# A change to a kernel

A Trainium2 kernel in raw Bass. Each change is traced through the code before it is run; then its result is given, and at the end why.

## The inputs

From the reference program:

~~~python
D_MODEL = 1024
BATCH = 1
SEQ = 256
DEPTH = 1
D_FF = 2816
PLE_DIM = 256
HG_HEADS = 4
HG_KDIM = 128
HG_VDIM = 128
HG_FDIM = HG_HEADS * HG_KDIM
HG_WIDTH = HG_HEADS * HG_VDIM
CHUNK = 64
MLA_HEADS = 4
Q_LORA = 256
KV_LORA = 128
NOPE_DIM = 128
ROPE_DIM = 64
V_DIM = 128
QK_DIM = NOPE_DIM + ROPE_DIM
MLA_WIDTH = MLA_HEADS * V_DIM
QBLOCK = 128
ROPE_THETA = 10000.0
MIX_WIDTH = HG_WIDTH + MLA_WIDTH
IN_SIZES = (HG_FDIM, HG_FDIM, HG_WIDTH, HG_WIDTH, Q_LORA, KV_LORA, ROPE_DIM)
IN_WIDTH = sum(IN_SIZES)
EPS = 1e-6
POOL_GROUPS = 4
POOL_WINDOWS = (2, 4, 8, 16)
POOL_GROUP_W = 128
POOL_W = POOL_GROUPS * POOL_GROUP_W
POOL_OUT_GROUP_W = D_MODEL // POOL_GROUPS
ATTN_HEADS = 16
HEAD_DIM = 64
ATTN_W = ATTN_HEADS * HEAD_DIM
Q_BLOCK = 128
N_BRANCH = 2
IN_W = POOL_W + 3 * ATTN_W + ATTN_HEADS + N_BRANCH * D_MODEL
PEER_HEADS = 8
N_KEYS = 128
N_EXPERTS = N_KEYS * N_KEYS
PEER_HALF = 128
PEER_KEY_DIM = 2 * PEER_HALF
PEER_TOPK = 16
TOK_CHUNK = 128
N_MOD = 6
def setup_inputs(seed=0):
    out = dict(first_inputs(seed))
    for name, value in second_inputs(seed + 1).items():
        if name != "x":
            out[name + "_2"] = value
    return out
def setup_inputs(seed=0):
    import zlib
    import numpy as np
    out = dict(_drawn_inputs(seed))
    spreads = {}
    factors = {'ln_ffn1': 4.16,
     'ln_mix': 2.889,
     'hg_out_norm': 4.942,
     'q_a_norm': 8.0,
     'kv_a_norm': 7.815,
     'ln_ffn2': 5.098,
     'ln_ple': 64.0,
     'norm1_g_2': 4.739,
     'pool_scale_2': 6.008,
     'norm2_g_2': 31.832,
     'final_g_2': 7.905}
    for name, (base, spread) in spreads.items():
        noise = np.random.default_rng([zlib.crc32(name.encode()), seed]).standard_normal(out[name].shape)
        drawn = base * np.exp(spread * noise) if base else spread * noise
        out[name] = __import__('jax').numpy.asarray(drawn.astype(out[name].dtype))
    for name, factor in factors.items():
        out[name] = (out[name] * factor).astype(out[name].dtype)
    return out
~~~

## The kernel

This version passes the check below. Parts that the changes do not touch are left out, as marked.

~~~python
from contextlib import ExitStack
import numpy as np
import concourse.bass as bass
from concourse import mybir
P = 128
T = 256
TB = T // P
D = 1024
C = D // P
FF = 2816
FC = FF // P
FB = FF // T
HH = 4
ROPE = 64
QK = 128 + ROPE
AH = 16
AD = 64
# ... lines 18 to 21 left out
SLOT = C * T
TILE = SLOT // 2
RAW = 2
TILES = 4
BANKS = 4
# ... lines 27 to 33 left out
FEW = 4
DIAGS = 8
UNITS = PH * TB
ARENA = 18608
# ... lines 38 to 52 left out
S_PLE = S_DOWN2 + C
S_IN2 = S_PLE + 4
N_IN2 = 22
S_OUT2 = S_IN2 + N_IN2
S_PQ = S_OUT2 + 4
S_END = S_PQ + PH
DOWN_SLOTS = C * FC // (2 * C)
def weight_slot(n):
    return n + (DOWN_SLOTS - C) * ((n >= S_IN) + (n >= S_PLE))
W_END = weight_slot(S_END)
def tiles_after(n):
    for first in (S_DOWN1, S_DOWN2):
        if first <= n < first + C:
            return 2 * weight_slot(first) + -(-FC * (n - first + 1) // C)
# ... lines 67 to 73 stand in the diff
    return tile % 2 == 0 and not busy
def low_part(tile):
    mine = on_vector(tile)
# ... lines 77 to 95 left out
LOOPED = 2
# ... lines 97 to 102 left out
    at, out = 0, {}
# ... lines 104 to 107 left out
VEC, N_VEC = columns([("ffn1", C), ("mix", C), ("ffn2", C), ("ple", C), ("final1", C), ("norm1", C),
                      ("norm2", C), ("pool_scale", C), ("hg_norm", HH), ("q_a", 2), ("kv_a", 1),
                      ("lb", 2 * HH), ("b_mod", 6 * C), ("b_f", 1)])
CON, N_CON = columns([("ident", P), ("swap", ROPE), ("causal", 2 * P), ("iota", TK), ("inv_freq", 1),
# ... lines 112 to 118 stand in the diff
    def __call__(self, ins, apart=False):
        self.n += 1
        ins.then_inc(self.sem, 1)
        self.eng.wait_ge(self.sem, self.turn + self.n)
# ... lines 123 to 131 left out
def program(nc, a, out):
    with ExitStack() as ctx:
        sems = {}
        def S(name):
            if name not in sems:
                sems[name] = ctx.enter_context(nc.semaphore(name))
            return sems[name]
        def sb(name, shape, dt=F32):
            return ctx.enter_context(nc.sbuf_tensor(name, shape, dt))
        ps = ctx.enter_context(nc.psum_tensor("ps", [P, 8, 512], F32))
# ... lines 142 to 148 stand in the diff
        lev_mask = sb("lev_mask", [P, LEVELS + 1, P], I32)
        inv_count = sb("inv_count", [P, 4, T])
        h = sb("h", [P, C, T])
        sq = sb("sq", [P, C, T])
        ones = sb("ones", [P, P])
        zeros = sb("zeros", [P, P])
        pT = sb("pT", [P, 2, T])
        eps = sb("eps", [P, 2])
        mod = sb("mod", [P, 6 * C])
        coef = sb("coef", [P, 4 * C])
# ... lines 159 to 161 left out
        with nc.sbuf_tensor("rows_s", [P, 2 * D], F32) as rows_s:
            pass
        wf = sb("wf", [P, C, 96])
        std = sb("std", [P, 2, T])
        cos = sb("cos", [ROPE, T])
        rstd = sb("rstd", [P, 2, T])
        rinv = sb("rinv", [P, 2 * TB])
        with nc.sbuf_tensor("rows_w", [P, 4, 2 * D], F32) as rows_w:
            pass
        whi = sb("whi", [P, TILES, TILE], F32R)
        wlo = sb("wlo", [P, TILES, TILE], F32R)
        with nc.sbuf_tensor("rows_x", [P, 2, 2 * D], F32) as rows_x:
            pass
        nh = sb("nh", [P, C, T], F32R)
        nl = sb("nl", [P, C, T], F32R)
        with nc.sbuf_tensor("arena", [P, ARENA], F32) as arena:
# ... lines 178 to 187 left out
        def heads(ap, n):
            return ap.rearrange("p (h t) -> p h t", h=n)
        def V(name, j=0, n=1):
            lo = VEC[name][0] + j
            return vec[:, lo:lo + n]
        def K(name, rows=P):
            lo, hi = CON[name]
            return con[0:rows, lo:hi]
        ident = K("ident")
# ... lines 197 to 229 left out
        at = 0
# ... lines 231 to 238 left out
        qT = heads(e["qT"], 4)
        h2 = e["h2"].rearrange("p (b n) -> p b n", b=TB)
        gtrow, fgrow = small[:, PH * 512:PH * 512 + D], e["qT"]
        gtb = inv_count[:, :, :].rearrange("p g t -> p (g t)").rearrange("p (c t) -> p c t", c=C)
        rows_a = heads(e["rows"], 6)
        out_rows = h[:, :, :].rearrange("p c t -> p (c t)").rearrange("p (b n) -> p b n", b=TB)
        scores = small[:, 0:PH * 512].rearrange("p (h b n) -> p h b n", h=PH, b=TB)
# ... lines 246 to 251 stand in the diff
            hd = i % 4
            return pr[:, hd * P:(hd + 1) * P] if i < 4 else pr[:, 512 + hd * T:512 + (hd + 1) * T]
        def blocks(ap):
            return ap.rearrange("p (k n) -> p k n", k=C)
# ... lines 256 to 270 left out
        def unit(j):
            def at(slot, first, size):
                return e["few"][:, slot * 96 + first:slot * 96 + first + size]
            ring, chosen, weighing = j % FEW, j if j < FEW else 0, min(j, LOOPED)
            return {"expo": at(ring, 0, 16), "total": at(ring, 16, 1), "less": at(chosen, 17, 1),
                    "inv": at(weighing, 18, 1), "dots": at(weighing, 32, 16), "act": at(weighing, 48, 16),
                    "w": at(weighing, 64, 16), "index": at(ring, 80, 16).bitcast(U32),
                    "vals": e["vals"][:, chosen * 64:(chosen + 1) * 64]}
        def turn_of_ring(j, first, size):
            return e["few"][:, bass.ds((j & (FEW - 1)) * 96 + first, size)]
        block = ctx.enter_context(nc.Block())
# ... lines 282 to 289 stand in the diff
                return src[at, :, :] if isinstance(at, int) else src[bass.ds(at, 1), :, :].rearrange("a p n -> p (a n)")
            def load(slot, turn=0):
                r, src = slot % RAW, row(a["w"], turn + slot)
                if slot >= RAW:
                    for t in range(2):
                        name, n = low_part(2 * (slot - RAW) + t)
# ... lines 296 to 298 left out
                sp.dma_start(ring[:, r, :], src).then_inc(S(f"landed{r}"), 16)
# ... lines 300 to 305 left out
            def load_later(i):
                if i in (0, 2, 4):
                    at = slice(i * N_SMALL // 6, (i + 2) * N_SMALL // 6)
                    sp.dma_start(small[:, at], a["small"][:, at]).then_inc(S("small_landed"), 16)
# ... lines 310 to 345 left out
            sp.wait_ge(S("tiles_done"), tiles_after(S_OUT))
# ... lines 347 to 358 left out
            sp.wait_ge(S("low_x"), 7 * C)
# ... lines 360 to 368 left out
            sp.dma_start(out[P:T, 512:D], out_rows[:, 1, 512:D]).then_inc(S("stored"), 16)
            sp.wait_ge(S("stored"), 16 * 3)
        @block.tensor
        def _(pe):
            mm = nc.tensor.matmul
            def bank(n, turn=0):
                if n >= BANKS:
                    pe.wait_ge(S("banks_freed"), turn + (n - BANKS + 1))
                return n % BANKS
# ... lines 378 to 384 stand in the diff
                    tile = 2 * weight_slot(n) + t
                    hi, lo = split_tile(tile, turn)
                    to = pair(r)[:, t, :]
                    for k in range(C):
                        if split_at is not None and t == 0:
                            pe.wait_ge(S("high_x"), split_at * C + k + 1)
                        mm(to, hi[:, k, :], nh[:, k, :], start=(k == 0), stop=False)
                        mm(to, lo[:, k, :], nh[:, k, :], start=False, stop=False)
                    for k in range(C):
                        if split_at is not None and t == 0:
                            pe.wait_ge(S("low_x"), split_at * C + k + 1)
                        last = mm(to, hi[:, k, :], nl[:, k, :], start=False, stop=(k == C - 1))
                    last.then_inc(S("tiles_done"), 1)
                    if between and t == 0:
                        between()
            def tokens(n):
# ... lines 401 to 405 left out
                hi, lo = (w[:, at:at + 2, :].rearrange("p t (k n) -> p t k n", k=C) for w in (whi, wlo))
                for b in range(TB):
                    for k in range(C):
                        cols = slice(b * P, (b + 1) * P)
# ... lines 410 to 414 left out
            def keep_busy(n, bank):
                for _ in range(n):
                    mm(ps[:, bank, 3 * P:4 * P], ones[:, :], ones[:, :], start=True, stop=True, skip_group_check=True)
# ... lines 418 to 426 left out
            def square_sum(m, c):
                if c == 0 and m in ADDED:
                    pe.wait_ge(S("squares_added"), ADDED.index(m) + 1)
                else:
                    pe.wait_ge(S("squared"), m * C + c + 1)
                if c == 0 and m:
                    pe.wait_ge(S("std_ready"), m)
# ... lines 434 to 436 left out
                if c == C - 1:
                    last.then_inc(S("sum_ready"), 1)
            def spread(m):
                pe.wait_ge(S("root_inverted"), m + 1)
# ... lines 441 to 443 left out
                last.then_inc(S("spread"), 1)
            def swiglu(n, blocks_before, m, split_at):
# ... lines 446 to 455 left out
                for j in range(C):
                    r = bank(first + j)
                    to = ps[:, r, 0:T]
                    for k in range(FC):
# ... lines 460 to 463 left out
                        if at % C == 0:
                            hi, lo = split_tile(tile)
# ... lines 466 to 477 left out
            def plain_spread():
                pe.wait_ge(S("plain_inverted"), 1)
                for b in range(TB):
                    last = nc.tensor.transpose(ps[:, 7, T + b * P:T + (b + 1) * P],
                                               rinv[:, TB + b:TB + b + 1].to_broadcast([P, P]), ident)
                last.then_inc(S("plain_spread"), 1)
# ... lines 484 to 490 stand in the diff
                        for c in (2 * j - 2, 2 * j - 1):
                            square_sum(m, c)
                if m in ADDED:
# ... lines 494 to 505 stand in the diff
                if n >= 1:
                    pe.wait_ge(S("probsT_copied"), n)
# ... lines 508 to 512 left out
            def turn_probs(n, at):
                probs = at["pr"]
                pe.wait_ge(S("probs_scaled"), 2 * n + 1)
                for hd in range(4):
                    cols = slice(hd * P, (hd + 1) * P)
# ... lines 518 to 540 left out
            def level(n, q, k):
                pe.wait_ge(S("level_operands"), n + 1)
                if n == 0:
                    pe.wait_ge(S("std_ready"), 2)
# ... lines 545 to 556 left out
            def latent_sums():
# ... lines 558 to 561 left out
                mm(to[:, 1, :], ones[:, :], csq[:, 2, :], start=True, stop=True).then_inc(S("latent_ready"), 1)
# ... lines 563 to 644 left out
            for hd in range(HH):
                to = ps[:, hd // 2, (hd % 2) * T:(hd % 2 + 1) * T]
                cols = slice(hd * P, (hd + 1) * P)
# ... lines 648 to 660 left out
            def mla_value(hd):
                to = ps[:, 5 + hd // 2, (hd % 2) * T:(hd % 2 + 1) * T]
                pt = m["prT"]
                cols = slice(hd * P, (hd + 1) * P)
# ... lines 665 to 683 left out
            def forget():
                pe.wait_ge(S("shifted"), C)
# ... lines 686 to 703 left out
            def fa_value(group):
                def value(hd):
# ... lines 706 to 708 left out
                    pt, cols = s["prT"], slice(head * AD, (head + 1) * AD)
# ... lines 710 to 718 left out
            def fa_values(group):
                if group == 0:
                    pe.wait_ge(S("banks_freed"), S_IN2 + 12)
                values(group + 1, fa_value(group))
            def pool_product(g):
# ... lines 724 to 733 left out
                last.then_inc(S("pool_ready"), 1)
            slot = S_IN2 + 12
            pe.wait_ge(S("decay_rows"), 4)
            pe.wait_ge(S("banks_freed"), S_IN2 + 8)
# ... lines 738 to 760 left out
            features(slot + 8, halves=(1,))
            pool_product(1)
            fa_turn(3)
            features(slot + 9, halves=(0,))
            pool_product(2)
            features(slot + 9, halves=(1,))
# ... lines 767 to 774 stand in the diff
                    pe.wait_ge(S(f"landed{slot % RAW}"), 16 * (slot // RAW + 1))
                else:
                    pe.wait_ge(S(f"query_landed{hd}"), 16)
                raw = buffer(query_home(hd))
                return [blocks(raw[:, t * TILE:(t + 1) * TILE]) for t in range(2)]
            def first_scores(b):
                pe.wait_ge(S("queries_copied"), b + 1)
                if b == 0:
                    pe.wait_ge(S("keys_landed"), 16)
                for p in range(2):
# ... lines 785 to 803 stand in the diff
                for t in range(2):
                    for k in range(C):
                        last = mm(pair(r)[:, t, :], w[t][:, k, :], sq[:, k, :], start=(k == 0), stop=(k == C - 1))
                    if t == 0:
                        between()
                last.then_inc(S("queried"), 1)
# ... lines 810 to 818 left out
            def turn_around(src, n):
# ... lines 820 to 822 left out
                elif turned == 1:
                    pe.wait_ge(S("banks_freed"), S_PQ + 1)
# ... lines 825 to 832 left out
            def turn_residual():
                pe.wait_ge(S("banks_freed"), S_END)
# ... lines 835 to 839 left out
            def weigh(acc, j, k, rows, first=False):
                pe.wait_ge(S("diagonals"), j * TK + (k + 1))
                half = mm(ps[:, acc, :], diagonal(k), rows[:, D:D + 512], start=first, stop=False,
                          skip_group_check=True)
                if k == TK - 1:
                    half.then_inc(S("half_weighed"), 1)
                mm(ps[:, acc + 1, :], diagonal(k), rows[:, D + 512:2 * D], start=first, stop=False,
                   skip_group_check=True).then_inc(S("weighed"), 1)
            def weigh_unit(acc, j, opens=False):
# ... lines 849 to 855 stand in the diff
                    if n == 27:
                        key_scores(PH - 1)
                if step == "query" and n == 1:
                    query(1, lambda: first_scores(1))
                    for part in range(2):
                        turn_around(sq, part)
                    pe.wait_ge(S("gate_columns"), 1)
# ... lines 863 to 877 left out
        def _(act):
# ... lines 879 to 886 left out
            def square(m, c):
                if m == 0:
                    act.wait_ge(S(f"x_landed{c // (C // 2)}"), 16)
                else:
                    n = {1: S_DOWN1, 2: S_OUT, 3: S_DOWN2, 4: S_PLE, 5: S_OUT2}[m] + (c if m in (1, 3) else c // 2)
                    if m != 4:
                        product(n)
                    act.wait_ge(S("banks_freed"), n + 1)
                if m:
                    act.wait_ge(S("sum_ready"), m)
                fn(sq[:, c, :], h[:, c, :], ACT.Square).then_inc(S("squared"), 1)
            def load_root():
                fn(std[:, 1, 4:5], eps[:, 0:1], ACT.Sqrt)
            def root(m):
# ... lines 901 to 926 stand in the diff
                while tile < min(n, 2 * weight_slot(S_PQ)):
                    high(tile, turn)
                    tile += 1
            def product(n, turn=0):
                highs(tiles_after(n) + TILES, turn)
                act.wait_ge(S("tiles_done"), turn * 2 + tiles_after(n))
            def high_x(c, x=sq):
                fn(nh[:, c, :], x[:, c, :], ACT.Copy).then_inc(S("high_x"), 1)
# ... lines 935 to 950 left out
            def sines():
                act.wait_ge(S("angle"), 1)
                own(fn(sin[:, :], ang[:, 0, :], ACT.Sin))
                fn(cos[:, :], ang[:, 0, :], ACT.Sin, scale=0.5).then_inc(S("sines"), 1)
            def gate(n, b, before, turn=0):
# ... lines 956 to 958 left out
                fn(silu[:, :, :], pair(n % BANKS), ACT.Silu).then_inc(S("silu_ready"), 1)
                product(n + 1, turn)
                act.wait_ge(S("banks_freed"), turn + n + 2)
                fn(gh[:, 2 * b:2 * b + 2, :] if isinstance(b, int) else gh[:, bass.ds(b * 2, 2), :],
                   silu[:, :, :], ACT.Copy).then_inc(S("high_gu"), 1)
# ... lines 964 to 985 left out
            def copied(slot, *ins):
                ins[-1].then_inc(S("banks_freed"), 1)
            act.wait_ge(S("banks_freed"), S_IN)
# ... lines 989 to 997 left out
            act.wait_ge(S("banks_freed"), S_IN + 5)
            fn(csq[:, 0:2, :], cq[:, 0:2, :], ACT.Square).then_inc(S("latent_squared"), 1)
# ... lines 1000 to 1002 left out
            fn(csq[:, 2, :], cq[:, 2, :], ACT.Square).then_inc(S("latent_squared"), 1)
# ... lines 1004 to 1014 left out
            fn(std[:, 1, :], ps[:, 6, T:2 * T], ACT.Sqrt, bias=eps[:, 0:1], scale=1.0 / P).then_inc(S("latent_copied"), 1)
# ... lines 1016 to 1029 left out
            def ple_out(j, bank):
                act.wait_ge(S("ple_ready"), j + 1)
                fn(ple[:, 2 * j:2 * j + 2, :], pair(bank), ACT.Copy).then_inc(S("ple_copied"), 1)
# ... lines 1033 to 1037 left out
            fn(m["o"], ps[:, 0:2, :].rearrange("p b n -> p (b n)"), ACT.Copy).then_inc(S("hg_copied"), 1)
            act.wait_ge(S("hg_sums"), 1)
            fn(ostd[:, :, :].rearrange("p h t -> p (h t)"), ps[:, 2:4, :].rearrange("p b n -> p (b n)"), ACT.Sqrt,
               bias=eps[:, 0:1], scale=1.0 / P).then_inc(S("hg_std"), 1)
            def exponentials(n, at):
                for i in range(8):
                    x = prob_columns(at["pr"], i)
                    act.wait_ge(S("logits"), 8 * n + i + 1)
                    ins = fn(x, x, ACT.Exp, scale=-1.0, bias=at["st"][:, i:i + 1], accum_out=at["st"][:, 8 + i:9 + i])
                    if i % 4 == 3:
                        ins.then_inc(S("probs_exp"), 1)
            def turned_probs(n, prT):
# ... lines 1050 to 1052 left out
                fn(prT, ps[:, 5:8, :].rearrange("p b n -> p (b n)"), ACT.Copy).then_inc(S("probsT_copied"), 1)
# ... lines 1054 to 1075 left out
            for j in range(4):
# ... lines 1077 to 1079 left out
                fn(silu[:, :, :], pair((S_PLE + j) % BANKS), ACT.Sigmoid).then_inc(S("ple_gate"), 1)
                if j < 3:
                    highs(before + TILES)
                else:
                    load_root()
                square(4, 2 * j)
                square(4, 2 * j + 1)
# ... lines 1087 to 1093 stand in the diff
                for j in range(4):
                    product(base + j)
                    src = pair((base + j) % BANKS)
                    fn(dst[0:AD, 4 * j:4 * j + 4:2, :], src[0:AD, :, :], ACT.Copy)
                    copied(base + j, fn(dst[AD:P, 4 * j + 1:4 * j + 4:2, :], src[AD:P, :, :], ACT.Copy))
                    if base == S_IN2 and j == 2:
                        act.wait_ge(S("decay_abs"), 1)
                        own(fn(fl[0:96, 1, :], fl[0:96, 1, :], ACT.Exp))
                        fn(fl[0:96, 1, :], fl[0:96, 1, :], ACT.Ln, bias=1.0).then_inc(S("decay_log"), 1)
# ... lines 1103 to 1131 left out
            highs(first + 43)
            exponentials(4, s)
            in2_out(7)
            in2_out(8)
            turned_probs(4, s["prT"])
            in2_out(9)
# ... lines 1138 to 1149 stand in the diff
                act.wait_ge(S("chosen"), j + 1)
                fn(u["expo"], u["vals"][:, 32:48], ACT.Exp, bias=u["less"], accum_out=u["total"]
                   ).then_inc(S("gates_exp"), 1)
            def turned_out(to):
                nonlocal turned
# ... lines 1155 to 1164 stand in the diff
                act.wait_ge(S("queried"), hd + 2)
                if hd >= 2:
                    act.wait_ge(S("key_scores"), hd)
                fn(qT[:, hd % 2 * 2:hd % 2 * 2 + 2, :], pair((S_PQ + hd) % BANKS), ACT.Copy
                   ).then_inc(S("queries_copied"), 1)
            def scores_out(hd):
                act.wait_ge(S("key_scores"), hd + 2)
                fn(scores[:, hd, :, :].rearrange("p b n -> p (b n)"), ps[:, (S_PQ + hd) % BANKS, :], ACT.Copy
                   ).then_inc(S("banks_freed"), 1)
            def activate(j, q, first, size):
# ... lines 1175 to 1179 left out
                for k in range(first, first + size):
# ... lines 1181 to 1183 left out
                    fn(diagonal(g), ident, ACT.Copy, scale=u["w"][:, k:k + 1]).then_inc(S("diagonals"), 1)
            def finish(b):
                if b == 1:
                    fn(lb[:, 7, 3:4], eps[:, 0:1], ACT.Sqrt)
                for x in range(2):
                    at = slice(x * 512, (x + 1) * 512)
                    act.wait_ge(S("summed"), 2 * b + x + 1)
                    fn(squares[:, 2 * x:2 * x + 2, :], out_rows[:, b, at].rearrange("p (k n) -> p k n", k=2), ACT.Square,
                       accum_out=lb[:, 4 + b, x:x + 1]
                       ).then_inc(S("squares_summed"), 1)
                act.wait_ge(S("squares_summed"), 2 * b + 2)
# ... lines 1195 to 1203 stand in the diff
            for n in range(2):
                turned_out(gtrow[:, n * 512:(n + 1) * 512])
            scores_out(1)
# ... lines 1207 to 1245 left out
            fn(out_rows[:, 1, 0:512], e["junk"][:, 0:512], ACT.Copy, scale=lb[:, 7, 1:2]).then_inc(S("second_ready"), 1)
# ... lines 1247 to 1249 left out
        def _(dve):
            v = nc.vector
            own = Chain(dve, S("dve_own"), S("dve_waited"))
            def cols(ap, n):
                return ap.unsqueeze(2).to_broadcast([ap.shape[0], ap.shape[1], n])
            def over(ap, n):
                return ap.unsqueeze(1).to_broadcast([ap.shape[0], n, ap.shape[1]])
            def inverse_std(m):
                dve.wait_ge(S("std_ready"), m + 1)
                v.reciprocal(rinv[:, 0:TB], std[:, 0, 0:TB]).then_inc(S("root_inverted"), 1)
            def scaled(m, gain, to, sem):
                dve.wait_ge(S("spread"), m + 1)
                for c in range(C):
                    v.scalar_tensor_tensor(to[:, c, :], h[:, c, :], gain[:, c:c + 1], ps[:, 4, T:2 * T], ALU.mult,
                                           ALU.mult).then_inc(S(sem), 1)
            def norm(m, gain, to, sem):
                inverse_std(m)
                scaled(m, gain, to, sem)
            tile = 0
            def lows(n, turn=0):
                nonlocal tile
                while tile < min(n, 2 * weight_slot(S_PQ)):
                    if on_vector(tile):
                        low(v, dve, tile, turn).then_inc(S("low_dve"), 1)
                    tile += 1
            def product(n, turn=0):
                lows(tiles_after(n) + TILES, turn)
                dve.wait_ge(S("tiles_done"), turn * 2 + tiles_after(n))
            def low_x(at, x=sq):
                for c in range(C):
                    dve.wait_ge(S("high_x"), at * C + c + 1)
                    v.tensor_tensor(nl[:, c, :], x[:, c, :], nh[:, c, :].bitcast(F32), ALU.subtract
                                    ).then_inc(S("low_x"), 1)
            def low_shifted(at, first):
                for c in range(C):
                    dve.wait_ge(S("high_x"), at * C + c + 1)
                    v.scalar_tensor_tensor(nl[:, c, :], sq[:, c, :], mod[:, first + c:first + c + 1],
                                           nh[:, c, :].bitcast(F32), ALU.add, ALU.subtract).then_inc(S("low_x"), 1)
# ... lines 1288 to 1293 left out
            def angles(part):
                if part == 0:
                    rows = V("lb", 0, 2 * HH).rearrange("p (r h) -> p r h", r=2)
                    own(v.tensor_tensor(lb[:, 4, :], rows[:, 0, :], rows[:, 1, :], ALU.max))
                    v.tensor_tensor(lb[:, 0:2, :], rows, over(lb[:, 4, :], 2), ALU.subtract).then_inc(S("lb_shifted"), 1)
# ... lines 1299 to 1328 left out
            def weighted(j, turn=0, parts=(0, 1)):
# ... lines 1330 to 1333 left out
                for t in parts:
                    ins = v.tensor_tensor_reduce(out=wm[:, r, t, :], in0=wm[:, r, t, :], in1=c_rows, scale=1.0,
                                                 scalar=0.0, op0=ALU.mult, op1=ALU.add,
                                                 accum_out=mod_raw[:, r, t:t + 1])
                if 1 in parts:
                    own(ins)
                    if isinstance(turn, int):
                        to, bias = mod[:, 2 * j:2 * j + 2], V("b_mod", 2 * j, 2)
                    else:
                        to = mod[:, bass.ds(turn * 2 + 2 * j, 2)]
                        bias = vec[:, bass.ds(turn * 2 + (VEC["b_mod"][0] + 2 * j), 2)]
# ... lines 1345 to 1397 left out
            def widen(n):
                z = 2 ** n
                src, dst = m[f"b{n % 2}"], m[f"b{(n + 1) % 2}"]
                blocks = HH * T // z
# ... lines 1402 to 1463 left out
            for hd in range(HH):
                ins = v.scalar_tensor_tensor(ho[:, hd, :], ho[:, hd, :], V("hg_norm", hd), osq[:, hd, :], ALU.mult, ALU.mult)
# ... lines 1466 to 1483 left out
            def modulated_gain(gain, scale_at, also=None):
                co = coef[:, 0:C]
                own(v.tensor_scalar(coef[:, C:2 * C], mod[:, scale_at:scale_at + C], 1.0, None, ALU.add))
                own(v.tensor_tensor(co, coef[:, C:2 * C], gain, ALU.mult))
                if also is not None:
                    own(v.tensor_tensor(co, co, also, ALU.mult))
# ... lines 1490 to 1494 left out
            for j in range(4):
# ... lines 1496 to 1501 left out
                v.tensor_tensor(h[:, 2 * j:2 * j + 2, :], silu[:, :, :], h[:, 2 * j:2 * j + 2, :], ALU.add
                                ).then_inc(S("banks_freed"), 1)
# ... lines 1504 to 1510 left out
            v.reciprocal(rinv[:, TB:2 * TB], std[:, 1, 0:TB]).then_inc(S("plain_inverted"), 1)
            dve.wait_ge(S("plain_spread"), 1)
            for c in range(C):
                ins = v.scalar_tensor_tensor(h[:, c, :], h[:, c, :], V("final1", c), ps[:, 7, T:2 * T], ALU.mult, ALU.mult)
# ... lines 1515 to 1541 left out
            def attended(group):
                dve.wait_ge(S("attended"), group + 2)
                dve.wait_ge(S("banks_freed"), S_IN2 + 15 + group)
                two = slice(2 * group, 2 * group + 2)
                v.tensor_tensor(gb[:, two, :], gb[:, two, :], pair(4), ALU.mult).then_inc(S("attended_read"), 1)
            def pool_gated(g):
                dve.wait_ge(S("pool_ready"), g + 1)
                dve.wait_ge(S("banks_freed"), S_IN2 + 19 + g)
# ... lines 1550 to 1554 left out
            def branch(g):
                dve.wait_ge(S("pool_read"), g + 1)
                dve.wait_ge(S("attended_read"), g + 2)
                two = slice(2 * g, 2 * g + 2)
                v.tensor_tensor(gb[:, two, :], gb[:, two, :], ga[:, two, :], ALU.add).then_inc(S("branches"), 1)
            scale = float(AD) ** -0.5
# ... lines 1561 to 1582 left out
            lows(first + 46)
            pool_gated(2)
            branch(1)
            lows(first + 47)
            branch(2)
            pool_gated(3)
# ... lines 1589 to 1605 stand in the diff
            def top16(values, to_values, to_index, spare, apart=False):
                own(v.max(to_values[:, 0:8], values), apart)
                v.max_index(to_index[:, 0:8], to_values[:, 0:8], values)
# ... lines 1609 to 1611 left out
            def choose_keys(j, p):
# ... lines 1613 to 1615 left out
                else:
                    dve.wait_ge(S("banks_freed"), S_PQ + head + 1)
# ... lines 1618 to 1629 left out
            def half_experts(lo):
# ... lines 1631 to 1644 left out
                v.scalar_tensor_tensor(unit(0)["index"][:, at], value[:, 0, :], float(NK), value[:, 1, :],
                                       ALU.mult, ALU.add).then_inc(S("first_indices"), 1)
# ... lines 1647 to 1669 left out
            def choose_experts(j):
                expert_lists()
                v.scalar_tensor_tensor(unit(j)["index"], work[:, 576:592], float(NK), work[:, 592:608],
                                       ALU.mult, ALU.add).then_inc(S("indices"), 1)
# ... lines 1674 to 1706 left out
            def choose_turn(j, part):
# ... lines 1708 to 1719 left out
                else:
                    expert_lists()
                    dve.wait_ge(S("weighed"), (j + (AHEAD - FEW + 1)) * TK)
                    v.scalar_tensor_tensor(turn_of_ring(j + AHEAD, 80, 16).bitcast(U32), work[:, 576:592], float(NK),
                                           work[:, 592:608], ALU.mult, ALU.add).then_inc(S("indices"), 1)
# ... lines 1725 to 1752 left out
            def scaled_last():
                own(v.tensor_tensor(e["junk"][:, 0:512], out_rows[:, 1, 0:512], fgrow[:, 0:512], ALU.mult))
                dve.sem_inc(S("gained"), 1)
                inverse(1)
# ... lines 1757 to 1765 stand in the diff
            dve.wait_ge(S("turned_copied"), 2)
            dots(0, 0, GROUP)
# ... lines 1768 to 1780 left out
            dve.wait_ge(S("banks_freed"), S_PQ + PH)
# ... lines 1782 to 1796 left out
        def _(pool):
# ... lines 1798 to 1802 left out
            g.memset(ones[:, :], 1.0).then_inc(S("constants"), 2)
            def add_square(m, c):
                pool.wait_ge(S("squared"), m * C + c + 1)
                own(g.tensor_tensor(sq[:, 0, :], sq[:, 0, :], sq[:, c, :], ALU.add))
                if c == C - 3:
                    pool.sem_inc(S("squares_added"), 1)
# ... lines 1809 to 1823 left out
            pool.wait_ge(S("tiles_done"), tiles_after(S_IN - 1))
# ... lines 1825 to 1832 left out
            pool.wait_ge(S("tiles_done"), tiles_after(S_PLE - 1))
# ... lines 1834 to 1844 left out
            pool.wait_ge(S("banks_freed"), S_IN2 + 14)
            t0 = 16
            n = S_IN2 + 16
            for dst, src, first, lag in ((s1, up, 0, 1), (s2, s1, 1, 2), (s4, s2, 1, 4), (s8, s4, 1, 8)):
                groups = dst.shape[1]
                own(g.tensor_tensor(dst[:, :, t0:t0 + T], src[:, first:first + groups, t0:t0 + T],
                                    src[:, first:first + groups, t0 - lag:t0 - lag + T], ALU.add))
# ... lines 1852 to 1854 left out
            for k, src in enumerate((s1, s2, s4, s8)):
                own(g.tensor_tensor(pooled[:, k, :], src[:, 0, t0:t0 + T], inv_count[:, k, :], ALU.mult))
# ... lines 1857 to 1866 stand in the diff
                    pool.wait_ge(S("indices"), j + 1)
                home, freed = HOMES[g]
# ... lines 1869 to 1882 left out
def constants():
# ... lines 1884 to 1903 left out
    at = np.arange(P)
    masks = np.zeros((P, LEVELS + 1, P), np.int32)
    masks[:, 0] = np.eye(P)
    for n in range(LEVELS):
        sb, tb = at[:, None] >> n, at[None, :] >> n
# ... lines 1909 to 1911 left out
def kernel(**inputs):
# ... lines 1913 to 1920 left out
    def blocks(w):
        k, n = w.shape[0] // P, w.shape[1] // P
        return w.reshape(k, P, n, P).transpose(2, 0, 1, 3).reshape(n * k, P, P)
# ... lines 1924 to 1943 left out
    for at in (0, 16, 64, 80):
# ... lines 1945 to 1950 left out
    small = np.concatenate([slots(x["w_q_up"][0], HH * QK)[0], x["w_kv_up"][0], slots(x["w_ple_proj"][0], D)[0],
# ... lines 1952 to 1974 left out
~~~

## The check

Each version is built for the chip and then run in the instruction-level simulator with its race detector on. The run must end, and the outputs must be finite and agree with the reference within bounds. A version can fail by a data race, a semaphore race, a deadlock, NaN or inf, wrong values, a read of memory that it has not written, or a refusal by the build. The simulator fills memory that was never written with NaN and refuses most reads of bytes that still belong to an earlier tile.

## Change 1, to the kernel above

~~~diff
--- before.py
+++ after.py
@@ -67,7 +67,7 @@
     return 2 * weight_slot(n) + 2
 def on_vector(tile):
     n = tile // 2
-    if weight_slot(S_PLE + 2) <= n < weight_slot(S_OUT2 + 2):
+    if weight_slot(S_PLE + 2) <= n < weight_slot(S_OUT2 + 2) or n == weight_slot(S_OUT2 + 3):
         return True
     busy = any(weight_slot(lo) <= n < weight_slot(hi) for lo, hi in ((S_IN + 2, S_OUT + 2), (S_OUT2 + 2, S_PQ)))
     busy = busy or n in (weight_slot(S_DOWN1) + 2, weight_slot(S_DOWN2) + 2)
@@ -112,7 +112,7 @@
                       ("is_value", 1), ("not_value", 1), ("sel_q", AH), ("sel_k", AH)])
 SMALL, N_SMALL = columns([("w_q_up", 2 * HH * QK), ("w_kv_up", HH * 2 * P), ("w_ple", 2 * D),
                           ("w_pool", 4 * T)])
-ADDED = (1, 2, 3, 5)
+ADDED = (1, 2, 3)
 class Chain:
     def __init__(self, eng, sem, apart):
         self.eng, self.sem, self.waited, self.n, self.turn = eng, sem, apart, 0, 0
@@ -142,7 +142,12 @@
         ring = sb("ring", [P, RAW, SLOT])
         vec = sb("vec", [P, N_VEC])
         con = sb("con", [P, N_CON])
-        small = sb("small", [P, N_SMALL])
+        with nc.sbuf_tensor("small", [P, N_SMALL], F32) as small:
+            pass
+        small_head = sb("small_head", [P, TILE])
+        last_hi = sb("last_hi", [P, 2, TILE], F32R)
+        last_lo = sb("last_lo", [P, 2, TILE], F32R)
+        small_tail = sb("small_tail", [P, N_SMALL - 5 * TILE])
         keys = sb("keys", [P, 2 * PH, P])
         with nc.sbuf_tensor("rows_l", [P, 2 * D], F32) as rows_l:
             pass
@@ -246,6 +251,18 @@
         squares = scores[:, 0:4, 0, :]
         ple = keys[:, :, :].rearrange("p a b -> p (a b)").rearrange("p (c t) -> p c t", c=C)
         both_gains = coef[:, 2 * C:4 * C].rearrange("p (c x) -> p c x", x=2)
+        last_tiles = 2 * weight_slot(S_OUT2 + 3)
+        def hi_home(tile):
+            if tile < last_tiles:
+                return whi[:, tile % TILES, :]
+            return last_hi[:, tile - last_tiles, :]
+        def lo_home(tile):
+            if tile < last_tiles:
+                return wlo[:, tile % TILES, :]
+            return last_lo[:, tile - last_tiles, :]
+        norm_banks = (4, 7)
+        def of_block(b):
+            return slice(b * P, (b + 1) * P)
         def pair(r):
             return ps[:, r, :].rearrange("p (t n) -> p t n", t=2)
         def prob_columns(pr, i):
@@ -282,8 +299,8 @@
         def low(v, eng, tile, turn=0):
             eng.wait_ge(S("high_w"), turn * 2 + tile + 1)
             at = (tile % 2) * TILE
-            return v.tensor_tensor(wlo[:, tile % TILES, :], ring[:, tile // 2 % RAW, at:at + TILE],
-                                   whi[:, tile % TILES, :].bitcast(F32), ALU.subtract)
+            return v.tensor_tensor(lo_home(tile), ring[:, tile // 2 % RAW, at:at + TILE],
+                                   hi_home(tile).bitcast(F32), ALU.subtract)
         @block.sync
         def _(sp):
             def row(src, at):
@@ -378,7 +395,7 @@
             def split_tile(tile, turn=0):
                 name, n = low_part(tile)
                 pe.wait_ge(S(name), turn + n)
-                return blocks(whi[:, tile % TILES, :]), blocks(wlo[:, tile % TILES, :])
+                return blocks(hi_home(tile)), blocks(lo_home(tile))
             def features(n, turn=0, split_at=None, between=None, halves=(0, 1)):
                 r = bank(n, turn)
                 for t in halves:
@@ -484,7 +501,7 @@
             def open_sums(bank):
                 mm(ps[:, bank, 0:T], zeros[:, :], ones[:, :].unsqueeze(1).to_broadcast([P, TB, P]), start=True,
                    stop=False, skip_group_check=True)
-            def residual(slot, split_at, m, opened=()):
+            def residual(slot, split_at, m):
                 for j in range(4):
                     features(slot + j, split_at=None if j else split_at)
                     if j >= 1 and m not in ADDED:
@@ -494,12 +511,7 @@
                     square_sum(m, 0)
                 square_sum(m, C - 2)
                 square_sum(m, C - 1)
-                if opened:
-                    bank(slot + 4)
-                    for r in opened:
-                        open_sums(r)
-                else:
-                    keep_busy(3, bank=(slot + 2) % BANKS)
+                keep_busy(3, bank=(slot + 2) % BANKS)
                 spread(m)
                 keep_busy(3, bank=(slot + 2) % BANKS)
             def attention(n, score):
@@ -767,8 +779,46 @@
             pool_product(3)
             pe.wait_ge(S("pool_read"), 3)
             fa_values(3)
-            first_banks = (S_PQ % BANKS, 5)
-            residual(S_OUT2, 6, 5, opened=first_banks)
+            def out_block(j, b, halves=(0, 1)):
+                n = S_OUT2 + j
+                if b == 0:
+                    bank(n)
+                else:
+                    pe.wait_ge(S("first_added"), j)
+                for t in halves:
+                    hi, lo = split_tile(2 * weight_slot(n) + t)
+                    to = pair(n % BANKS)[:, t, of_block(b)]
+                    for k in range(C):
+                        mm(to, hi[:, k, :], nh[:, k, of_block(b)], start=(k == 0), stop=False)
+                        mm(to, lo[:, k, :], nh[:, k, of_block(b)], start=False, stop=False)
+                    for k in range(C):
+                        last = mm(to, hi[:, k, :], nl[:, k, of_block(b)], start=False, stop=(k == C - 1))
+                if 1 in halves:
+                    last.then_inc(S("out_blocks"), 1)
+            def block_sums(b, chunks):
+                for c in chunks:
+                    pe.wait_ge(S("squared"), 5 * C + 1 + (3 * b + c // 2 if c >= 2 else 0))
+                    last = mm(ps[:, norm_banks[b], 0:P], sq[:, c, of_block(b)], ones[:, :], start=(c == 0),
+                              stop=(c == C - 1))
+                if C - 1 in chunks:
+                    last.then_inc(S("sum_ready"), 1)
+            def block_spread(b):
+                pe.wait_ge(S("root_inverted"), 6 + b)
+                nc.tensor.transpose(ps[:, norm_banks[b], T:T + P], rinv[:, b:b + 1].to_broadcast([P, P]), ident
+                                    ).then_inc(S("spread"), 1)
+            first_banks = (5, S_PQ % BANKS)
+            features(S_OUT2, split_at=6)
+            out_block(1, 0)
+            block_sums(0, (0, 1))
+            out_block(2, 0)
+            block_sums(0, (2, 3))
+            out_block(3, 0)
+            block_sums(0, (4, 5))
+            open_sums(first_banks[0])
+            out_block(1, 1, (0,))
+            block_sums(0, (6, 7))
+            out_block(1, 1, (1,))
+            block_spread(0)
             def query_weights(hd):
                 if hd < RAW:
                     slot = weight_slot(S_PQ + hd)
@@ -785,19 +835,14 @@
                     last = mm(ps[:, 6 + b, p * P:(p + 1) * P], qT[:, p, b * P:(b + 1) * P], keys[:, p, :],
                               start=True, stop=True)
                 last.then_inc(S("key_scores"), 1)
-            def first_query():
+            def first_query(b):
                 w = query_weights(0)
-                for b in range(TB):
-                    cols = slice(b * P, (b + 1) * P)
-                    for k in range(C):
-                        if b == 0:
-                            pe.wait_ge(S("shifted"), C + k + 1)
-                        for t in range(2):
-                            last = mm(ps[:, first_banks[b], t * P:(t + 1) * P], w[t][:, k, :], sq[:, k, cols],
-                                      start=False, stop=(k == C - 1), skip_group_check=True)
-                        if b == 1 and k == 1:
-                            first_scores(0)
-                    last.then_inc(S("queried"), 1)
+                for k in range(C):
+                    pe.wait_ge(S("shifted"), (1 + b) * C + k + 1)
+                    for t in range(2):
+                        last = mm(ps[:, first_banks[b], t * P:(t + 1) * P], w[t][:, k, :], sq[:, k, of_block(b)],
+                                  start=False, stop=(k == C - 1), skip_group_check=True)
+                last.then_inc(S("queried"), 1)
             def query(hd, between):
                 w = query_weights(hd)
                 r = bank(S_PQ + hd)
@@ -849,7 +894,15 @@
                 for k in range(TK):
                     weigh(acc, j, k, expert_rows(LOOPED * TK + k), opens and k == 0)
             assert TK % SLOTS == 0 and TK % DIAGS == 0
-            first_query()
+            first_query(0)
+            out_block(2, 1)
+            first_scores(0)
+            out_block(3, 1)
+            block_sums(1, range(C))
+            bank(S_PQ)
+            open_sums(first_banks[1])
+            block_spread(1)
+            first_query(1)
             for step, n in tensor_order():
                 if step == "weigh" and n < LOOPED * TK:
                     weigh(4, n // TK, n % TK, expert_rows(n), n == 0)
@@ -901,26 +954,26 @@
                 act.wait_ge(S("sum_ready"), m + 1)
                 fn(std[:, 0, 0:TB], ps[:, 4, 0:T:P], ACT.Sqrt, bias=eps[:, 1:2] if m == 4 else eps[:, 0:1], scale=1.0 / D
                    ).then_inc(S("std_ready"), 1)
-            def shift(k, first):
-                for c in range(C if k == 0 else 0):
+            def shift(first):
+                for c in range(C):
                     act.wait_ge(S("scaled"), c + 1)
                     fn(nh[:, c, :], sq[:, c, :], ACT.Identity, bias=mod[:, first + c:first + c + 1]
                        ).then_inc(S("high_x"), 1)
-                if k == 0:
-                    highs(tiles_after(S_PLE + 3) + TILES)
-                    act.wait_ge(S("low_x"), 6 * C)
+                highs(tiles_after(S_PLE + 3) + TILES)
+                act.wait_ge(S("low_x"), 6 * C)
                 for c in range(C):
-                    act.wait_ge(S("scaled"), k * C + c + 1)
                     fn(sq[:, c, :], sq[:, c, :], ACT.Identity, bias=mod[:, first + c:first + c + 1]
                        ).then_inc(S("shifted"), 1)
             def high(tile, turn=0):
                 slot = tile // 2
                 if tile % 2 == 0:
                     act.wait_ge(S(f"landed{slot % RAW}"), turn * (16 // RAW) + 16 * (slot // RAW + 1))
-                if tile >= TILES:
+                if tile >= last_tiles:
+                    act.wait_ge(S("pool_ready"), 4)
+                elif tile >= TILES:
                     act.wait_ge(S("tiles_done"), turn * 2 + (tile - TILES + 1))
                 at = (tile % 2) * TILE
-                fn(whi[:, tile % TILES, :], ring[:, slot % RAW, at:at + TILE], ACT.Copy).then_inc(S("high_w"), 1)
+                fn(hi_home(tile), ring[:, slot % RAW, at:at + TILE], ACT.Copy).then_inc(S("high_w"), 1)
             tile = 0
             def highs(n, turn=0):
                 nonlocal tile
@@ -1087,7 +1140,7 @@
             act.wait_ge(S("sum_ready"), 5)
             fn(std[:, 1, 0:TB], ps[:, 4, 1:T:P], ACT.Sqrt, bias=eps[:, 0:1], scale=1.0 / D).then_inc(S("plain_std"), 1)
             root(4)
-            shift(0, 0)
+            shift(0)
             act.wait_ge(S("padded"), 1)
             act.wait_ge(S("banks_freed"), S_IN2)
             for dst, base in ((qp, S_IN2), (kp, S_IN2 + 4)):
@@ -1138,12 +1191,31 @@
             for c in range(C):
                 act.wait_ge(S("branches"), c // 2 + 1)
                 high_x(c, gb)
-            for c in range(C):
-                square(5, c)
-                if c == C - 3:
-                    load_root()
-            root(5)
-            shift(1, 3 * C)
+            highs(2 * weight_slot(S_PQ))
+            def square_block(j, b):
+                if b == 0:
+                    act.wait_ge(S("first_added"), j)
+                else:
+                    act.wait_ge(S("banks_freed"), S_OUT2 + j + 1)
+                two = slice(2 * j, 2 * j + 2)
+                fn(sq[:, two, of_block(b)], h[:, two, of_block(b)], ACT.Square).then_inc(S("squared"), 1)
+            def block_root(b):
+                act.wait_ge(S("sum_ready"), 6 + b)
+                fn(std[:, 0, b:b + 1], ps[:, norm_banks[b], 0:1], ACT.Sqrt, bias=eps[:, 0:1], scale=1.0 / D
+                   ).then_inc(S("std_ready"), 1)
+            def block_shift(b, first):
+                for c in range(C):
+                    act.wait_ge(S("scaled"), (1 + b) * C + c + 1)
+                    fn(sq[:, c, of_block(b)], sq[:, c, of_block(b)], ACT.Identity, bias=mod[:, first + c:first + c + 1]
+                       ).then_inc(S("shifted"), 1)
+            act.wait_ge(S("banks_freed"), S_OUT2 + 1)
+            act.wait_ge(S("sum_ready"), 5)
+            fn(sq[:, 0:2, :], h[:, 0:2, :], ACT.Square).then_inc(S("squared"), 1)
+            load_root()
+            for j in range(1, 4):
+                square_block(j, 0)
+            block_root(0)
+            block_shift(0, 3 * C)
             turned = 0
             def gate_exp(j):
                 u = unit(j)
@@ -1155,10 +1227,11 @@
                 act.wait_ge(S("turned"), turned + 1)
                 fn(to, ps[:, 6 + turned % 2, :], ACT.Copy).then_inc(S("turned_copied"), 1)
                 turned += 1
-            def first_out(b):
+            def first_query_out(b):
                 act.wait_ge(S("queried"), b + 1)
-                fn(qT[:, 0:2, b * P:(b + 1) * P], heads(ps[:, (S_PQ % BANKS, 5)[b], 0:T], 2), ACT.Copy
+                fn(qT[:, 0:2, of_block(b)], heads(ps[:, (5, S_PQ % BANKS)[b], 0:T], 2), ACT.Copy
                    ).then_inc(S("queries_copied"), 1)
+            def first_scores_out(b):
                 act.wait_ge(S("key_scores"), b + 1)
                 fn(scores[:, 0, b, :], ps[:, 6 + b, 0:T], ACT.Copy).then_inc(S(("first_copied", "banks_freed")[b]), 1)
             def query_out(hd):
@@ -1195,9 +1268,15 @@
                 act.wait_ge(S("first_half"), b + 1)
                 fn(lb[:, 6 + b, 0:1], lb[:, 4 + b, 1:2], ACT.Sqrt, bias=lb[:, 6 + b, 2:3], scale=1.0 / D
                    ).then_inc(S("last_std"), 1)
-            act.wait_ge(S("banks_freed"), S_PQ)
-            first_out(0)
-            first_out(1)
+            first_query_out(0)
+            square_block(1, 1)
+            first_scores_out(0)
+            for j in range(2, 4):
+                square_block(j, 1)
+            block_root(1)
+            block_shift(1, 3 * C)
+            first_query_out(1)
+            first_scores_out(1)
             query_out(1)
             for n in range(2):
                 turned_out(h2[:, 0, n * 512:(n + 1) * 512])
@@ -1589,17 +1668,36 @@
             attended(3)
             branch(3)
             low_x(6, gb)
-            for j in range(4):
-                product(S_OUT2 + j)
+            modulated_gain(V("norm2", 0, C), 4 * C)
+            def out_added(j, at, sem):
                 for t in range(2):
                     c = 2 * j + t
-                    ins = v.scalar_tensor_tensor(h[:, c, :], pair((S_OUT2 + j) % BANKS)[:, t, :],
-                                                 mod[:, 2 * C + c:2 * C + c + 1], h[:, c, :], ALU.mult, ALU.add)
-                ins.then_inc(S("banks_freed"), 1)
-            modulated_gain(V("norm2", 0, C), 4 * C)
-            norm(5, coef[:, 0:C], sq, "scaled")
-            v.tensor_tensor(gtb, cols(mod[:, 5 * C:6 * C], P),
-                            ones[:, :].unsqueeze(1).to_broadcast([P, C, P]), ALU.mult).then_inc(S("gate_columns"), 1)
+                    ins = v.scalar_tensor_tensor(h[:, c, at], pair((S_OUT2 + j) % BANKS)[:, t, at],
+                                                 mod[:, 2 * C + c:2 * C + c + 1], h[:, c, at], ALU.mult, ALU.add)
+                ins.then_inc(S(sem), 1)
+            def block_added(j, b):
+                dve.wait_ge(S("out_blocks"), 3 * b + j)
+                out_added(j, of_block(b), ("first_added", "banks_freed")[b])
+            def block_inverse(b):
+                dve.wait_ge(S("std_ready"), 6 + b)
+                v.reciprocal(rinv[:, b:b + 1], std[:, 0, b:b + 1]).then_inc(S("root_inverted"), 1)
+            def block_scaled(b):
+                dve.wait_ge(S("spread"), 6 + b)
+                for c in range(C):
+                    v.scalar_tensor_tensor(sq[:, c, of_block(b)], h[:, c, of_block(b)], coef[:, c:c + 1],
+                                           ps[:, norm_banks[b], T:T + P], ALU.mult, ALU.mult).then_inc(S("scaled"), 1)
+            product(S_OUT2)
+            out_added(0, slice(0, T), "banks_freed")
+            lows(2 * weight_slot(S_PQ))
+            for j in range(1, 4):
+                block_added(j, 0)
+            block_inverse(0)
+            block_scaled(0)
+            block_added(1, 1)
+            def gate_columns():
+                v.tensor_tensor(gtb, cols(mod[:, 5 * C:6 * C], P),
+                                ones[:, :].unsqueeze(1).to_broadcast([P, C, P]), ALU.mult
+                                ).then_inc(S("gate_columns"), 1)
             iota = K("iota")
             work, index = e["wk"], e["sel"].bitcast(U32)
             cand = work[:, 0:256]
@@ -1757,9 +1855,14 @@
                 dve.sem_inc(S("inverted"), 1)
                 v.scalar_tensor_tensor(out_rows[:, 1, 512:D], out_rows[:, 1, 512:D], lb[:, 7, 1:2], fgrow[:, 512:D],
                                        ALU.mult, ALU.mult).then_inc(S("out_ready"), 1)
+            block_added(2, 1)
             choose(0, 0)
+            block_added(3, 1)
             choose(0, 1)
+            block_inverse(1)
             choose_first()
+            block_scaled(1)
+            gate_columns()
             choose(1, 0)
             choose(1, 1)
             choose(1, 2)
@@ -1857,10 +1960,10 @@
             split(n, n + 1)
             g.tensor_tensor(pooled[:, :, :], pooled[:, :, :], up[:, :, t0:t0 + T], ALU.subtract).then_inc(S("pooled"), 1)
             split(n + 1, S_PQ)
-            for c in range(1, C - 2):
-                add_square(5, c)
             def fetch(j, k):
                 g = j * TK + k
+                if j == 0 and k == 0:
+                    pool.wait_ge(S("spread"), 7)
                 if j == 0 and k in (0, TK // 2):
                     pool.wait_ge(S("first_indices"), 1 + (k > 0))
                 elif k == 0:
~~~

### Trace

1. The diff, hunk by hunk.
 - `on_vector`: slot S_OUT2+3 moves to the vector engine; `ADDED` drops 5.
 - `small` becomes an alias over `small_head`, `last_hi`, `last_lo`, `small_tail`. New: `hi_home`/`lo_home`, `norm_banks = (4, 7)`, `of_block`; `low` and `split_tile` use the homes.
 - `residual` loses `opened`. PE gets `out_block`, `block_sums`, `block_spread` (`out_blocks`, `first_added`), `first_banks` swapped, and `first_query(b)`.
 - ACT: `shift` has no k; `high` waits on `pool_ready` for the last tiles; `square_block`, `block_root`, `block_shift`; split first outputs.
 - DVE: `block_added`, `block_inverse`, `block_scaled`, a later `gate_columns`, a new order with `choose`.
 - Pool: `add_square(5, c)` goes; `fetch` waits `spread` 7.

2. Space. TILE = 1024. N_SMALL = 1536 + 1024 + 2048 + 1024 = 5632. The pieces are 1024 + 2048 + 2048 + 512 = 5632, so there is no growth. `last_hi` is columns 1024–3071 and `last_lo` 3072–5119 of `small`.

3. Are weights still needed under these tiles? `w_ple` covers 2560–4607 and `w_pool` 4608–5631. `high` waits `pool_ready` 4, which `pool_product(3)` raises. TensorE matmuls complete in program order, as the Trainium skill's tensor page states, so earlier readers on PE are done. DVE's `low` waits `high_w`, after that wait. Closed.

4. Later writers of `small`: `scores` for head 0 is 0–511 and for head 1 is 512–1023, both in the head piece. Head 2 starts at 1024 and `gtrow` is 4096–5119. Both are written by ACT after `key_scores` or `turned`, which PE raises after `out_block(3, 1)`. Closed.

5. Tile buffers. Let L = 2*weight_slot(S_OUT2). `features(S_OUT2)` raises `tiles_done` to L+2; `out_block` raises it no further. Does `high` ask for more? Tiles L+2 to L+5 ask for L-1, L, L+1, L+2. L+6 and L+7 ask only for `pool_ready`. The printed `product(S_OUT2)` on DVE asks for L+2. Wide enough. Tiles L+4, L+5 reuse the buffers of L, L+1, which are read by then.

6. Low halves. DVE's `product` runs `lows(L+6)`, which does up to L+3 and skips L+4, L+5 (Pool's, since slot S_OUT2+2 is busy). `lows(2 * weight_slot(S_PQ))` then does L+6, L+7. ACT reaches these through `highs` with all `high_x` already issued, so PE can supply `tiles_done` L+2. The body of Pool's `split` is left out; its range already covered DVE slots before, so a test on `on_vector` is implied by the passing code's counts. No cycle here.

7. Counts. `squared` is 40 after m=4; the joint square of chunks 0, 1 gives 41, block 0 gives 42–44, block 1 gives 45–47. `block_sums` waits 41 for c<2; c=2, b=0: 42; c=6, b=0: 44; c=2, b=1: 45; c=6, b=1: 47. `sum_ready`, `std_ready`, `root_inverted`, `spread` all stand at 5 and go to 6, 7 in single-engine order. `scaled` and `shifted` stand at C = 8 and are waited at (1+b)*8+c+1. `out_blocks` is 1, 2, 3 then 4, 5, 6 against 3*b+j; `halves=(0,)` does not increment. All agree.

8. `banks_freed`: `out_added(0)` gives S_OUT2+1, block 1 of j=1..3 gives S_OUT2+2..S_PQ, and `first_scores_out(1)` gives S_PQ+1. DVE and ACT both increment; is that ordered? ACT passes `square_block(3, 1)`, which waits S_OUT2+4 = S_PQ, before its increment. Closed.

9. PSUM. Block 1 of bank j writes after `first_added` ≥ j, so no PE write meets DVE's read of block 0; the new `start=True` clears bits of finished columns only. Bank 4 sums begin after `squared` 41, hence after DVE's `attended(3)` read of `pair(4)`. The sums in bank 4 are interleaved only with other banks, so their bits survive. Bank 5 is opened after that and no other start touches it before `first_query(0)`. `bank(S_PQ)` waits S_OUT2+1 before opening bank S_PQ % 4. Bank 7: `first_scores(1)` writes it after `queries_copied` 2, behind `shifted` 24, behind DVE's last read in `block_scaled(1)`. Closed.

10. `sq` in place. `block_scaled(0)` overwrites block 0 after `spread` 6, issued behind the block 0 sums. Chunks 0, 1 of block 1 keep their squares until `block_sums(1)`, and `block_scaled(1)` waits `spread` 7. Initial squares overwrite the shifted values: PE's `forget` read precedes `features(S_OUT2)`, whose result `banks_freed` S_OUT2+1 proves. Orientation: `sq` block as stationary against `ones` puts tokens on partitions, and `ps[:, bank, 0:1]` is read per token. The values are as before.

11. Deadlock walk. PE: out(1..3,0), out(1,1), spread 0, query 0, out(2,1), scores 0, out(3,1), sums 1, spread 1, query 1. DVE: added(1..3,0), inverse, scaled 0, added(1,1), added(2,1), choose(0,0), added(3,1), choose(0,1), inverse 1, choose_first, scaled 1. `choose(0, 0)` needs `first_copied`; ACT issues that after `square_block(1, 1)`, needing only added(1,1). PE's scores 0 needs out(2,1), whose `first_added` 2 is long raised. `block_root(1)` needs added(3,1), before inverse 1 on DVE. Pool's `spread` 7 needs only inverse 1. `choose_first` is partly left out; nothing printed in it waits on ACT's later work. No cycle.

12. Gathers. `first_indices` can now rise before block 1 is finished. Are `whi`, `wlo`, `nh`, `nl`, `std` still read? `rows_w` and `rows_x` lie over the tiles and halves, `rows_s` over `wf`..`rstd` (768+512+256+512 = 2048), leaving `rinv` out. The new wait on `spread` 7 follows PE's last tile read and DVE's read of `std`. `gtb` lies in `inv_count`, under `rows_l`, and is now written after `first_indices`. Its reader on PE already required a wait in `fetch`; the `HOMES` table is left out, but any wait on the transposes also covers the DVE write through `gate_columns`.

13. Same-engine order on DVE: `block_scaled` reads `h` and `coef`. `h` comes back through ACT and PE semaphores, `coef` through `own`. Closed.

14. Weighing: no printed line yields a fault. The riskiest new access is the early gather over `whi`/`wlo`, closed by `pool.wait_ge(S("spread"), 7)`; next the last tiles over `small`, closed by `pool_ready` 4. Residual doubt lies in unprinted `HOMES` entries and the SP loads. The forecast is a pass.

Verdict before the run: it passes the check (chance of passing: 82 in 100).

### Result

The version passed the check. It also gave the right result on a Trainium2 chip.

## Why change 1 passed

A near version deadlocked:

~~~text
DeadlockException: Deadlock detected!
simulate(): machine quiescent with 10 timeline(s) still parked — deadlock:
  Core 0: ACT waits for DVE, DVE waits for ACT.
  The program has branches, so an instruction said to be still to come may never run.
  Core 0: ACT is stuck at I-7529 (EventSemaphore, just before kernel.py:1232): banks_freed (Sem133) is 103 and must be >= 104. DVE I-9476 (TensorScalarPtr, kernel.py:1676) would add 1, but comes 7 instructions after I-9465, where DVE is stuck; 8 more instructions would add to it.
[cut]
~~~

From that version to this one:

~~~diff
--- before.py
+++ after.py
@@ -1269,5 +1269,4 @@
                 fn(lb[:, 6 + b, 0:1], lb[:, 4 + b, 1:2], ACT.Sqrt, bias=lb[:, 6 + b, 2:3], scale=1.0 / D
                    ).then_inc(S("last_std"), 1)
-            act.wait_ge(S("banks_freed"), S_PQ)
             first_query_out(0)
             square_block(1, 1)
~~~

The near version breaks at the new handshake for head 0. DVE now runs `block_added(2, 1)`, `choose(0, 0)`, `block_added(3, 1)`. The first `choose` works on block 0's scores, which ACT delivers in `first_scores_out(0)`. ACT must therefore reach that copy before DVE adds j=3 of block 1.

In this version it does. `first_query_out(0)` waits only `queried` 1. `square_block(1, 1)` waits `banks_freed` S_OUT2 + 2, which `block_added(1, 1)` raises before any `choose`. The larger counts are waited on only after the copy.

The near version keeps one line ahead of `first_query_out(0)`: `act.wait_ge(S("banks_freed"), S_PQ)`. S_PQ is S_OUT2 + 4, which only `block_added(3, 1)` supplies. The message fits: ACT lacks one count (103 of 104), and DVE's `TensorScalarPtr` I-9476, which would supply it, comes after I-9465, where DVE is stuck. That DVE is parked in `choose(0, 0)` is likely: the printed part of the message says that DVE waits for ACT but does not name the semaphore, and part of `choose_keys` is left out. The printed lines rule the wait out on PE's side too: `block_added(3, 1)` needs `out_block(3, 1)`, which PE issues after `first_scores(0)`, and that waits `queries_copied` 1 from `first_query_out(0)`.

The kernel before the change had that wait too. There DVE made all four additions before any `choose`, so the wait could be met. The rule, from code and message: an engine must not wait for a count that its partner raises only after the waiting engine's own later output.

The trace in hindsight. The forecast was right. Step 11 decided it: its walk has ACT issue the block 0 scores after `square_block(1, 1)`, "needing only added(1,1)". That is the order the near version breaks. The step never mentions the removed `banks_freed` S_PQ wait, though the absence of that wait is what makes its walk true.



Left-out lines carried the `first_copied` wait in step 11, Pool's `split` in step 6, `forget` in step 10, and `HOMES` and `choose_first` in steps 11 and 12. The pass settles for this run that no deadlock or detected race arises there. The chip's right result is a separate run that agrees.

To carry over. When a phase is split into blocks and its additions are interleaved with a consumer's work, check each wait for the old phase's full count: it must go or move behind the output that the adding engine needs before its last addition.
